# A change to a kernel

A Trainium2 kernel in raw Bass. Each change is traced through the code before it is run; then its result is given, and at the end why.

## The inputs

From the reference program:

~~~python
D_MODEL = 1024
BATCH = 1
SEQ = 256
DEPTH = 2
MLA_HEADS = 8
MLA_Q_LORA = 512
MLA_KV_LORA = 256
MLA_NOPE = 128
MLA_ROPE = 64
MLA_V = 128
ROPE_THETA = 10000.0
DIFF_HEADS = 8
DIFF_HEAD_DIM = 64
D_FF_DENSE = 2816
N_EXPERTS = 8
TOP_K = 2
D_FF_EXPERT = 3584
Q_BLOCK = 128
EPS = 1e-6
N_DENSE = (DEPTH + 1) // 2
N_MOE = DEPTH // 2
W_CQ = MLA_Q_LORA
W_CKV = MLA_KV_LORA
W_KR = MLA_ROPE
W_DQ = DIFF_HEADS * 2 * DIFF_HEAD_DIM
W_DK = DIFF_HEADS * 2 * DIFF_HEAD_DIM
W_DV = DIFF_HEADS * 2 * DIFF_HEAD_DIM
D_IN = W_CQ + W_CKV + W_KR + W_DQ + W_DK + W_DV
MLA_OUT = MLA_HEADS * MLA_V
DIFF_OUT = DIFF_HEADS * 2 * DIFF_HEAD_DIM
kernel_name = "hybrid_mla_diffattn_gated_moe_encoder"
~~~

The reference program's inputs, by name, type and shape:

~~~text
x: float32 [1, 256, 1024]
positions: int32 [1, 256]
attn_norm_g: float32 [2, 1024]
w_in: float32 [2, 1024, 3904]
w_gate: float32 [2, 1024, 2048]
mla_q_norm_g: float32 [2, 512]
mla_kv_norm_g: float32 [2, 256]
mla_w_uq: float32 [2, 512, 1536]
mla_w_ukv: float32 [2, 256, 2048]
mla_qn_nope_g: float32 [2, 128]
mla_qn_rope_g: float32 [2, 64]
mla_kn_nope_g: float32 [2, 128]
mla_kn_rope_g: float32 [2, 64]
diff_qn_g: float32 [2, 64]
diff_kn_g: float32 [2, 64]
diff_lam_q1: float32 [2, 64]
diff_lam_k1: float32 [2, 64]
diff_lam_q2: float32 [2, 64]
diff_lam_k2: float32 [2, 64]
diff_subln_g: float32 [2, 128]
w_branch_a: float32 [2, 1024, 1024]
w_branch_b: float32 [2, 1024, 1024]
w_out: float32 [2, 1024, 1024]
ffn_norm_g: float32 [2, 1024]
dense_w_gate: float32 [1, 1024, 2816]
dense_w_up: float32 [1, 1024, 2816]
dense_w_down: float32 [1, 2816, 1024]
moe_w_router: float32 [1, 1024, 8]
moe_w_gate: float32 [1, 8, 1024, 3584]
moe_w_up: float32 [1, 8, 1024, 3584]
moe_w_down: float32 [1, 8, 3584, 1024]
~~~

## The kernel

This version passes the check below. Parts that the changes do not touch are left out, as marked.

~~~python
from contextlib import ExitStack
import numpy as np
import concourse.bass as bass
from concourse import mybir
F32 = mybir.dt.float32
F32R = mybir.dt.float32r
BF16 = mybir.dt.bfloat16
U32 = mybir.dt.uint32
I32 = mybir.dt.int32
ALU = mybir.AluOpType
ACT = mybir.ActivationFunctionType
AX = mybir.AxisListType
P = 128
T = 256
TT = T // P
D = 1024
DB = D // P
DEPTH = 2
HEADS = 8
QLB, KLB = 4, 2
ROPE = 64
HALF = ROPE // 2
# ... lines 23 to 25 left out
EXPERTS = 8
EXP_CHUNKS = 3584 // 512
CAP = P
MAX_ROUNDS = -(-T // CAP)
TWO_PI_HI, TWO_PI_MID = 6.28125, 0.0019350051879882812
TWO_PI_LO = float(2 * np.pi - 6.28125 - 0.0019350051879882812)
PI_IN = 3.1415925
ROUND = 12582912.0
LAMBDA_INIT = [0.8 - 0.6 * float(np.exp(-0.3 * l)) for l in range(DEPTH)]
def columns(*parts):
    at, n = {}, 0
    for name, width in parts:
# ... lines 38 to 47 stand in the diff
PIECES = dict(cq=(0, 3), kv=(1, 2), dq0=(4, 5), dk0=(6, 7), qr=(8,), v=(9,), qn0=(10,), kn=(11,),
              dv0=(12, 13), qn1=(14,), dq1=(15, 16), dv1=(17, 18), dk1=(19, 20), g0=(21, 22), g1=(23, 24), g2=(25, 26),
              g3=(27, 28), a0=(29, 30), a1=(31, 32), b0=(33, 34), b1=(35, 36), o=(37, 38, 39, 40))
# ... lines 51 to 58 left out
PRE = 2 * ATT_PIECES + len(DENSE)
PIECE = 2048
# ... lines 61 to 70 left out
CHUNKS = ("kv", "cq", "dq0", "dk0", "qr", "qn0", "kn0", "kn1", "qn1", "dq1", "dk1")
# ... lines 72 to 77 left out
BANKS = ("proj0", "proj1", "proj2", "score0", "score1", "trans0", "trans1", "ctx")
def bank_table():
    jobs, used = {}, {b: 0 for b in BANKS}
    def put(l, bank, *names):
        for name in names:
            jobs[l, name] = (bank, used[bank])
            used[bank] += 1
    def turns(l, which):
        put(l, "trans0", which + "0")
        put(l, "score0", which + "1")
        put(l, "trans0", which + "2")
        put(l, "score1", which + "3")
    for l in range(DEPTH):
# ... lines 91 to 96 stand in the diff
        put(l, "score1", "dq0.1", "v0.1", "v1.1", "kn0.1")
        for h in range(HEADS):
            put(l, f"score{h % 2}", f"S{h}")
        for d in range(HEADS):
            put(l, "score0", f"E{d}.0")
            put(l, "score1", f"E{d}.1")
# ... lines 103 to 140 left out
JOBS, MOE_START = bank_table()
# ... lines 142 to 146 left out
def along(k, rnd, per_rnd, e=0, per_e=0):
    v = k
    for reg, per in ((rnd, per_rnd), (e, per_e)):
        v = v + reg * per if isinstance(reg, int) else reg * per + v
    return v
def first_round(rnd):
    return isinstance(rnd, int) and rnd == 0
def gran(k, rnd, e=0):
    return along(k, rnd, GRANS, e, PER_EXPERT)
def step_no(c, rnd, e=0):
    return along(c, rnd, EXPERTS * EXP_CHUNKS, e, EXP_CHUNKS)
def step_use(name, s, rnd, e=0):
# ... lines 159 to 172 stand in the diff
        def place(name, shape, at, dt=F32):
            return nc.alloc_sbuf_tensor_at(name, [P] + shape, dt, offset=at)
        top = [SBUF_AT]
        def keep(name, shape, dt=F32):
            t = place(name, shape, top[0], dt)
            n = 4
            for s in shape:
                n *= s
# ... lines 181 to 187 stand in the diff
        eps = keep("eps", [1])
        mx, nmx, sums, rcp = (keep(n, [12]) for n in ("mx", "nmx", "sums", "rcp"))
        ss, ms, ry, rq = (keep(n, [STAT_COLS]) for n in ("ss", "ms", "ry", "rq"))
        ssx, msx, epsx, rsx, rqx = (keep(n, [2 * DEPTH, TT]) for n in ("ssx", "msx", "epsx", "rsx", "rqx"))
        rt = keep("rt", [6, TT, EXPERTS])
        sc1 = keep("sc1", [8, TT])
        back = keep("back", [5, 2, TT])
        back_at = keep("back_at", [2, TT], U32)
# ... lines 196 to 201 left out
        w_next, w_now = keep("w_next", [1]), keep("w_now", [1])
        idx = keep("idx", [1], U32)
        selb = keep("selb", [TT * EXPERTS], BF16)
        x_tok = keep("x_tok", [TT, D])
# ... lines 206 to 209 left out
        base = top[0]
        K = 1024
# ... lines 212 to 223 left out
        gates = place("gates", [TT, 2 * D], base + 44 * K)
        qrT = place("qrT", [HEADS // 2, T], base + 60 * K)
        v_mla = place("v_mla", [TT, D], base + 64 * K)
        ob = place("ob", [TT, D], base + 64 * K)
        hT_hi, hT_lo = (place(n, [DB, T], base + at * K, F32R) for n, at in (("hT_hi", 72), ("hT_lo", 80)))
        obT_hi, obT_lo = (place(n, [DB, T], base + at * K, F32R) for n, at in (("obT_hi", 72), ("obT_lo", 80)))
        oaT_hi, oaT_lo = (place(n, [DB, T], base + at * K, F32R) for n, at in (("oaT_hi", 88), ("oaT_lo", 96)))
# ... lines 231 to 236 stand in the diff
        rspare = place("rspare", [512], base + 109 * K + 512)
        junk = place("junk", [D], base + 109 * K + 512, BF16)
        lamv = place("lamv", [DEPTH, 4, 64], base + 44 * K)
# ... lines 240 to 243 left out
        ang, revs = (place(n, [TT, HALF], base + at * K) for n, at in (("ang", 52), ("revs", 53)))
# ... lines 245 to 253 left out
        grow = place("grow", [D], base + 32 * K)
        y_sent = place("y_sent", [D], base + 32 * K)
        y_hi = place("y_hi", [D], base + 32 * K, F32R)
        he_hi, he_lo = (place(n, [DB, CAP], base + at * K, F32R) for n, at in (("he_hi", 84), ("he_lo", 88)))
        hidT_hi, hidT_lo = (place(n, [4, CAP], base + at * K, F32R) for n, at in (("hidT_hi", 92), ("hidT_lo", 94)))
        hidT_end = [place(n, [4, CAP], base + at * K, F32R) for n, at in (("hidT_end_hi", 84), ("hidT_end_lo", 86))]
# ... lines 260 to 265 stand in the diff
        y_lo = place("y_lo", [D], base + 108 * K, F32R)
        zeros = place("zeros", [D], base + 108 * K)
        junk_r = place("junk_r", [D], base + 84 * K, BF16)
        ps = {b: ctx.enter_context(nc.psum_tensor(f"ps_{b}", [P, 2 * T], F32)) for b in BANKS}
        full = {b: sem(f"{b}_full") for b in BANKS}
        free = {b: sem(f"{b}_free") for b in BANKS}
# ... lines 272 to 276 left out
        piece_lo = sem("piece_lo")
        hi_used = sem("hi_used")
        piece_used = sem("piece_used")
# ... lines 280 to 286 stand in the diff
        angle_ready = sem("angle_ready")
        sin_ready = sem("sin_ready")
        lam_dot = sem("lam_dot")
# ... lines 290 to 342 left out
        y_hi_ready = sem("y_hi_ready")
# ... lines 344 to 353 left out
        gran_done = sem("gran_done")
# ... lines 355 to 359 left out
        y_ready = sem("y_ready")
# ... lines 361 to 374 left out
        def zbuf_before(l, name):
# ... lines 376 to 378 left out
            before = CHUNKS[i % len(CHUNKS)]
            return JOBS[i // len(CHUNKS), "KR" if before == "kv" else before + "b"]
        def table(which, k, t, n, half=slice(0, ROPE)):
            ap = tabs[:, which, k, t, half]
            return ap.unsqueeze(1).broadcast_to((P, n, ap.shape[-1]))
# ... lines 384 to 387 left out
        def x_count(l, which):
            return {(0, 0): 0, (0, 1): 4, (1, 0): 8, (1, 1): 12}[l, which]
# ... lines 390 to 398 stand in the diff
                if g >= RAW:
# ... lines 400 to 407 stand in the diff
            for dst, src in ((lamv[:], lam_vecs), (posr[:], pos_row), (posc[:], pos_col)):
                sp.dma_start(dst, src).then_inc(pos_in, 16)
# ... lines 410 to 412 left out
            sp.wait_ge(piece_used, at + 32)
            sp.dma_start(grow[:], ffn_row).then_inc(row_in, 16)
            sp.dma_start(wr[:], w_router).then_inc(row_in, 16)
            def fill(n, src):
                sp.dma_start(w_raw[n], src).then_inc(gran_full[n], 16)
            freed = [at + 32] * 4 + [at + 36, at + 37, at + 38] + [at + 40] * 4 + [at + 39, at + 40, at + 41]
            for n in range(WS):
                sp.wait_ge(piece_used, freed[n])
                fill(n, w_exp[n])
            sp.wait_ge(htok_ready, TT)
            sp.dma_start(h_rows.rearrange("(t p) d -> p t d", p=P), htok[:]).then_inc(rows_stored, 16)
            def one(arr, i):
                return arr[bass.ds(i, 1)].rearrange("a p n -> p (a n)")
            def refill(i, rnd):
                for n in range(WS):
                    sp.wait_ge(gran_done, along(n + 1 - WS, rnd, GRANS, i, WS))
# ... lines 429 to 431 left out
            sp.wait_ge(rounds_ready, 1)
            n = sp.value_load(nrnd[0:1, 0:1], min_val=1, max_val=MAX_ROUNDS)
            with sp.If(n > 1):
# ... lines 435 to 437 left out
                for half in range(2):
                    for t in range(TT):
                        sp.wait_ge(rows_out[t][half], MAX_ROUNDS)
            for half in range(2):
                for t in range(TT):
                    cols = slice(half * 512, (half + 1) * 512)
                    sp.wait_ge(rows_out[t][half], 1)
                    sp.dma_start(out[t * P:(t + 1) * P, cols], x_tok[:, t, cols]).then_inc(out_sent, 16)
            sp.wait_ge(out_sent, TT * 2 * 16)
        @block.tensor
        def _(pe):
            owed = []
            def release(sem_):
                owed.append(sem_)
# ... lines 452 to 457 left out
            def take(bank, n):
                pe.wait_ge(free[bank], n + 1)
                return ps[bank]
            def open_(l, name):
                return take(*JOBS[l, name])
            def mm(o, lhsT, rhs, k, n):
                m = nc.tensor.matmul(o, lhsT, rhs, start=(k == 0), stop=(k == n - 1))
                if k < n - 1:
                    pay(m)
                return m
            def three(o, x_h, x_l, w_h, w_l, first, last):
                m = nc.tensor.matmul(o, x_h, w_h, start=first, stop=False)
                pay(m)
                m2 = nc.tensor.matmul(o, x_l, w_h, start=False, stop=False)
                return m2, nc.tensor.matmul(o, x_h, w_l, start=False, stop=last)
            def product(l, job, g, t, x, k0, nk, w, c0=0, pitch=None, first=False, last=False, ends=False):
                bank, n = JOBS[l, job]
                o = take(bank, n) if first else ps[bank]
                x_h, x_l = x
# ... lines 477 to 483 left out
                if last:
                    m.then_inc(full[bank], 1)
# ... lines 486 to 491 left out
            def turn(l, job, srcs):
# ... lines 493 to 495 left out
                    m = nc.tensor.transpose(o[:, b * P:(b + 1) * P], src, c_("ident"))
                    if b < len(srcs) - 1:
                        pay(m)
                m.then_inc(full[bank], 1)
            def warm(l, job, n):
                bank, k = JOBS[l, job]
                o = take(bank, k)
                for i in range(n):
                    m = nc.tensor.transpose(o[:, 0:P], c_("ident"), c_("ident"))
# ... lines 505 to 510 stand in the diff
                if l == 0 and name == "x":
                    pe.wait_ge(x_in[min(j, 2)], 16)
# ... lines 513 to 516 left out
                turn(l, f"{name}{j}", blocks_of(x_tok, (2 * j, 2 * j + 1)))
# ... lines 518 to 527 left out
            def attention(l):
# ... lines 529 to 535 left out
                def first_piece():
                    for part, ready in enumerate((first_lo, piece_lo)):
                        pe.wait_ge(ready, 1)
                        pe.wait_ge(h_ready, 2 * part + 2)
                        for t in range(TT):
                            product(l, f"cq.{t}", at, t, h, 2 * part, 2, 512, 2 * part * 512, first=part == 0,
                                    ends=part == 1 and t == TT - 1)
# ... lines 543 to 559 left out
                def pair_scores(u):
# ... lines 561 to 567 left out
                    for q in range(TT):
                        for v, o, r in pair:
                            m = mm(o[:, q * T:(q + 1) * T], qrT[r, v // 2, q * P:(q + 1) * P], krT[r, :], TT + q, 4)
                            if q == TT - 1:
                                m.then_inc(full[JOBS[l, f"S{v}"][0]], 1)
                def scores(u):
                    d = u - HEADS
                    pe.wait_ge(operand, nth(OPERANDS, l, f"dk{d // 4}b"))
                    for c in range(2):
                        bank, _ = JOBS[l, f"E{d}.{c}"]
# ... lines 578 to 581 left out
                        m.then_inc(full[bank], 1)
# ... lines 583 to 590 left out
                def weigh(u):
                    pe.wait_ge(probT_ready, l * 2 * HEADS + u + 1)
                    o = open_(l, f"C{u}")
                    if u < HEADS:
                        pe.wait_ge(value, nth(VALUES, l, f"v{u // 4}.1"))
                        for k in range(TT):
                            m = mm(o[:, 0:T], blk(v_mla[:, k], u), probT[:, u % 2, k], k, TT)
                    else:
                        d = u - HEADS
                        pe.wait_ge(value, nth(VALUES, l, f"dv{d // 4}.1"))
                        for q in range(TT):
                            for k in range(TT):
                                m = mm(o[:, q * P:(q + 1) * P], probT[:, u % 2, k, q * P:(q + 1) * P],
                                       blk(v_diff[:, k], d), k, TT)
# ... lines 605 to 611 stand in the diff
                    proj("cq", 0, 0)
                    turn_x(l, "x", 2)
                    turn_x(l, "x", 3)
# ... lines 615 to 708 left out
                def out_(part, c, t):
# ... lines 710 to 712 left out
                    product(l, f"o{c}.{t}", g, t, mgT, 4 * part, 4, 512, first=part == 0, last=part == 1,
                            ends=t == TT - 1)
# ... lines 715 to 729 left out
            def dense(l):
                def in_(m, c, part, t):
# ... lines 732 to 734 left out
                    if c < FF_CHUNKS - 1:
                        product(l, f"ff{m}{c}.{t}", g, t, h, 4 * part, 4, 512, first=part == 0, last=part == 1,
                                ends=t == TT - 1)
# ... lines 738 to 787 left out
            def route(l):
# ... lines 789 to 801 left out
                m.then_inc(full["trans1"], 1)
# ... lines 803 to 806 left out
                E = EXPERTS
# ... lines 808 to 810 left out
                mm(o[:, 2 * E:4 * E], ranks[:, 1], selb[:, 0:2 * E], 0, 1).then_inc(full["proj2"], 1)
            def gather(bank_value):
                pe.wait_ge(rows_gained, 1)
                pe.wait_ge(gather_ready, 1)
                for half, bank in enumerate(("ctx", "trans1")):
# ... lines 816 to 820 left out
                    m.then_inc(full[bank], 1)
            def turn_rows(number, bank_value):
                pe.wait_ge(herow_in, number)
                for half, bank in enumerate(("ctx", "trans1")):
# ... lines 825 to 827 left out
                        m = nc.tensor.transpose(o[:, b * CAP:(b + 1) * CAP], herow[:, c:c + P], c_("ident"))
                    m.then_inc(full[bank], 1)
            def slot_columns(ready, value):
                pe.wait_ge(weights_ready, ready)
                o = take("proj2", value)
                for t in range(TT):
                    m = mm(o[:, 0:2], G[:, t], pair[:, t], t, TT)
                m.then_inc(full["proj2"], 1)
            def scatter_matrix(value):
                o = take("proj2", value)
                for t in range(TT):
                    m = nc.tensor.transpose(o[:, t * P:(t + 1) * P], G[:, t], c_("ident"))
# ... lines 840 to 847 stand in the diff
                    m = nc.tensor.matmul(o, a_hi, w_h, start=first, stop=False)
                    if owed:
                        m.then_inc(owed.pop(0), 1)
                    nc.tensor.matmul(o, a_lo, w_h, start=False, stop=False)
                    return nc.tensor.matmul(o, a_hi, w_l, start=False, stop=last)
                def granule(k, e):
                    pe.wait_ge(gran_lo, gran(k + 1, rnd, e))
                    return w_hi[k % HS][:], w_low[k % WS]
                def project(m_, s, e):
                    o = take(f"proj{m_}", step_use(f"proj{m_}", s, rnd, e))
                    for half in range(2):
                        if m_ == 0 and s % EXP_CHUNKS == 0:
                            pe.wait_ge(he_ready, along(2 * (s // EXP_CHUNKS) + half + 1, rnd, 2 * EXPERTS, e, 2))
                        h, lo_ = granule(first_gran(s) + 2 * m_ + half, e)
# ... lines 862 to 865 left out
                        if half == 0:
                            m.then_inc(gran_done, 1)
                    m.then_inc(full[f"proj{m_}"], 1)
# ... lines 869 to 871 left out
                def turn(s, e):
                    pe.wait_ge(hid_ready, step_use("hid", s + 1, rnd, e))
                    o = take("trans0", step_use("trans0", s, rnd, e))
                    for f in range(4):
                        m = nc.tensor.transpose(o[:, f * CAP:(f + 1) * CAP], hid_e[:, f * P:(f + 1) * P], c_("ident"))
                        if owed and f < 3:
                            m.then_inc(owed.pop(0), 1)
                    m.then_inc(full["trans0"], 1)
                def down(s, k0, e):
                    c = s % EXP_CHUNKS
                    if c == 0:
                        for b in range(2):
# ... lines 884 to 889 stand in the diff
                            turn(s + 1, e)
                        order = [(k, b) for k in range(2) for b in range(2)]
                        if half and c == EXP_CHUNKS - 1:
                            order = [(k, b) for b in range(2) for k in range(2)]
                        for k, b in order:
                            f = half * 2 + k
                            at_ = slice(k * D + b * 512, k * D + (b + 1) * 512)
                            m = three(ps[f"score{b}"][:], x_h[:, f], x_l[:, f], h[:, at_], lo_[:, at_],
                                      c == 0 and f == 0, c == EXP_CHUNKS - 1 and f == 3)
                            if c == EXP_CHUNKS - 1 and f == 3:
                                m.then_inc(full[f"score{b}"], 1)
                        if half == 0 or c < EXP_CHUNKS - 1:
                            m.then_inc(gran_done, 1)
# ... lines 903 to 930 left out
                for s in range(2, EXP_CHUNKS):
                    step(s, last)
                    if s == 3:
                        scatter_matrix(bank_use("proj2", EXPERTS, rnd))
                down(EXP_CHUNKS - 1, first_gran(EXP_CHUNKS), last)
# ... lines 936 to 944 stand in the diff
                if l % 2 == 0:
                    dense(l)
# ... lines 947 to 956 left out
        def _(act):
            def fresh(bank, n):
                act.wait_ge(full[bank], n + 1)
                return ps[bank]
            def of(l, name):
                return fresh(*JOBS[l, name])
            def gave(l, name):
                act.drain().then_inc(free[JOBS[l, name][0]], 1)
# ... lines 965 to 990 left out
            def row_squares(l, which):
                if (l, which) == (0, 0):
                    for part in range(3):
                        act.wait_ge(x_in[part], 16)
# ... lines 995 to 1002 left out
                roots(rsx[:, n], [(ssx[:, n], rsx[:, n], D, eps[:, 0:1])]).then_inc(xs_ready, 1)
            def sums_of(l, *names):
                parts = []
# ... lines 1006 to 1019 left out
                roots(ry[:, STAT[names[0]][0]:STAT[names[-1]][1]], parts).then_inc(squared, 1)
# ... lines 1021 to 1027 left out
            def roots_of(l, name):
# ... lines 1029 to 1032 left out
                parts = []
# ... lines 1034 to 1037 left out
                roots(ry[:, a:b], parts).then_inc(squared, 1)
# ... lines 1039 to 1313 left out
            def scatter_matrix(value):
                o = fresh("proj2", value)
                A(S[:], o[:, 0:T], ACT.Copy).then_inc(scatter_ready, 1)
                act.drain().then_inc(free["proj2"], 1)
            def experts(rnd):
                def high(k, e):
                    n = k % WS
                    act.wait_ge(gran_full[n], along((k // WS + 1) * 16, rnd, GRANS // WS * 16, e, PER_EXPERT // WS * 16))
                    if k >= HS or not first_round(rnd):
                        act.wait_ge(gran_done, gran(k + 1 - HS, rnd, e))
                    A(w_hi[k % HS][:], w_raw[n], ACT.Copy).then_inc(gran_hi, 1)
                def silu_of_gate(s, e):
                    o = fresh("proj0", step_use("proj0", s, rnd, e))
                    act.wait_ge(hid_ready, step_use("hid", s, rnd, e))
                    A(silu_e[:], o[:], ACT.Silu).then_inc(silu_ready, 1)
                    act.drain().then_inc(free["proj0"], 1)
                def turned(s, e):
                    o = fresh("trans0", step_use("trans0", s, rnd, e))
                    x_h = hidT_end[0] if isinstance(e, int) and e and s == EXP_CHUNKS - 1 else hidT_hi
# ... lines 1333 to 1343 stand in the diff
                    if s:
                        high(down0, e)
                    if s == EXP_CHUNKS + 1:
# ... lines 1347 to 1368 left out
                if first_round(rnd):
                    act.wait_ge(rsx_ready, 2 * DEPTH)
# ... lines 1371 to 1379 left out
                for s in range(2, EXP_CHUNKS):
                    step(s, last, s < EXP_CHUNKS - 1)
                    if s == 3:
                        scatter_matrix(bank_use("proj2", EXPERTS, rnd))
                turned(EXP_CHUNKS - 1, last)
# ... lines 1385 to 1394 stand in the diff
                    dense(l)
                else:
# ... lines 1397 to 1399 left out
            act.wait_ge(full["trans1"], MOE_START["trans1"])
            act.wait_ge(full["proj2"], MOE_START["proj2"])
# ... lines 1402 to 1408 left out
        def _(dve):
            V = nc.vector
            def fresh(bank, n):
                dve.wait_ge(full[bank], n + 1)
                return ps[bank]
            def of(l, name):
                return fresh(*JOBS[l, name])
            def gave(l, name):
                dve.drain().then_inc(free[JOBS[l, name][0]], 1)
# ... lines 1418 to 1421 left out
            def lo(g):
# ... lines 1423 to 1426 left out
                V.tensor_tensor(low[g % RAW][:, 0:w], raw[g % RAW][:, 0:w], high[g % HIGH][:, 0:w].bitcast(F32),
                                ALU.subtract).then_inc(piece_lo, 1)
# ... lines 1429 to 1432 left out
            def turned_x(l, name, j):
# ... lines 1434 to 1436 left out
                for b in range(2):
                    k = 2 * j + b
                    V.scalar_tensor_tensor(hT_lo[:, k], o[:, b * T:(b + 1) * T],
                                           g_(l, "ffn" if which else "attn", k), hT_hi[:, k].bitcast(F32),
                                           ALU.mult, ALU.subtract).then_inc(h_ready, 1)
# ... lines 1442 to 1513 left out
            def turned_lat(l, job, at, n):
                o = of(l, job)
                dve.wait_ge(lat_hi_ready, l * (KLB + QLB) + at + n)
                for b in range(n):
                    i = at + b
                    gain = g_(l, "kv_lat", i) if i < KLB else g_(l, "q_lat", i - KLB)
                    V.scalar_tensor_tensor(lat_lo[:, i], o[:, b * T:(b + 1) * T], gain, lat_hi[:, i].bitcast(F32),
                                           ALU.mult, ALU.subtract).then_inc(lat_ready, 1)
# ... lines 1522 to 1528 left out
                V.tensor_copy(pair[:, :, 1], c_("row_no"))
                for t in range(TT):
                    V.tensor_scalar(ang[:, t], c_("inv_freq"), poscf[:, t:t + 1], None, ALU.mult)
# ... lines 1532 to 1566 left out
            def attention(l):
                at = ATT_AT[l]
                def top(u):
# ... lines 1570 to 1578 left out
                    slope = c_("slope")[:, d:d + 1]
                    for c in range(2):
                        o = of(l, f"E{d}.{c}")
                        V.scalar_tensor_tensor(dprob[:, d % 2, c].rearrange("p a b -> p (a b)"),
                                               dist[:].rearrange("p a b -> p (a b)"), slope, o[:], ALU.mult, ALU.add)\
                            .then_inc(free[f"score{c}"], 1)
# ... lines 1585 to 1707 left out
                def low_ob(j):
                    o = of(l, f"ob{j}")
                    dve.wait_ge(ob_hi_ready, l * DB + 2 * j + 2)
                    for b in range(2):
                        k = 2 * j + b
                        V.scalar_tensor_tensor(obT_lo[:, k], o[:, b * T:(b + 1) * T], g_(l, "sub"),
                                               obT_hi[:, k].bitcast(F32), ALU.mult, ALU.subtract).then_inc(ob_ready, 1)
# ... lines 1715 to 1769 left out
            def first_low(k):
                dve.wait_ge(gran_hi, k + 1)
                V.tensor_tensor(w_low[k], w_raw[k], w_hi[k][:].bitcast(F32), ALU.subtract).then_inc(gran_lo, 1)
# ... lines 1773 to 1829 left out
            def route(l):
# ... lines 1831 to 1834 left out
                E = EXPERTS
# ... lines 1836 to 1863 left out
                        V.scalar_tensor_tensor(sc[:, t], src[:, t], sc1[:, m_, t:t + 1], c_("first_wins"),
                                               ALU.is_equal, ALU.mult)
# ... lines 1866 to 1869 left out
                        V.tensor_scalar(onehot[:, t], c_("first_wins"), sc1[:, f_, t:t + 1], None, ALU.is_equal)
# ... lines 1871 to 1873 left out
                dve.drain().then_inc(free["trans1"], 1)
# ... lines 1875 to 1897 left out
            def count_rounds(l):
                E = EXPERTS
# ... lines 1900 to 1913 left out
                    m = V.tensor_scalar(G[:, t], c_("slot_no"), slots_of[:, t, bass.ds(e, 1)], None, ALU.is_equal)
# ... lines 1915 to 1922 left out
                    m = V.tensor_scalar(G[:, t], c_("slot_no"), slots_of[:, t, 0:1], rsx[:, n, t:t + 1], ALU.is_equal,
                                        ALU.mult)
# ... lines 1925 to 1932 left out
            def slot_columns(value):
                o = fresh("proj2", value)
                V.tensor_copy(idx[:], o[:, 1:2]).then_inc(idx_ready, 1)
                V.tensor_copy(w_next[:], o[:, 0:1])
                dve.drain().then_inc(free["proj2"], 1)
            def weights_on():
# ... lines 1939 to 1951 stand in the diff
                    h = he_hi[:, half * 4:half * 4 + 4].rearrange("p a b -> p (a b)")
                    m = V.tensor_tensor(he_lo[:, half * 4:half * 4 + 4].rearrange("p a b -> p (a b)"),
                                        ps[bank][:], h.bitcast(F32), ALU.subtract)
                    m.then_inc(he_ready, 1)
                    dve.drain().then_inc(free[bank], 1)
# ... lines 1957 to 1962 left out
                        V.tensor_tensor(rt[:, 5, t], onehot[:, t], c_("first_wins"), ALU.mult)
# ... lines 1964 to 1983 left out
            def add_back(n, number):
                dve.wait_ge(back_in, number(16 * (n + 1)))
                t = n // 2
                V.tensor_tensor(x_tok[:, t], x_tok[:, t], herow[:], ALU.add).then_inc(back_added, 1)
                dve.drain()
            def experts(rnd):
# ... lines 1990 to 1993 left out
                def turned(s, e):
                    dve.wait_ge(hidT_hi_ready, step_no(s + 1, rnd, e))
                    x_h, x_l = hidT_end if isinstance(e, int) and e and s == EXP_CHUNKS - 1 else (hidT_hi, hidT_lo)
# ... lines 1997 to 1999 left out
                    dve.drain().then_inc(free["trans0"], 1)
                def hidden(s, e):
# ... lines 2002 to 2004 left out
                    dve.drain().then_inc(free["proj1"], 1)
                def step(s, e, more_steps=True):
# ... lines 2007 to 2009 left out
                    if s == EXP_CHUNKS + 1:
                        dve.wait_ge(y_hi_ready, along(2, rnd, 2 * EXPERTS, e, 2))
# ... lines 2012 to 2064 left out
                for s in range(2, EXP_CHUNKS):
                    step(s, last, s < EXP_CHUNKS - 1)
                    if s > 2:
                        add_back(s - 3, lambda n: along(n, rnd, 2 * TT * 16))
# ... lines 2069 to 2076 stand in the diff
                place8 = slots_of[:, :, 0:EXPERTS]
# ... lines 2078 to 2087 stand in the diff
                    dense(l)
                else:
                    route(l)
# ... lines 2091 to 2096 left out
        def _(pool):
            G_ = nc.gpsimd
            def tables(l):
                a, _ = CONST["rope_g"]
# ... lines 2101 to 2126 left out
            for l in range(DEPTH):
# ... lines 2128 to 2134 left out
                pool.wait_ge(full[bank], n + 1)
# ... lines 2136 to 2160 left out
            def gather_rows(rnd, e):
                pool.wait_ge(idx_ready, along(1, rnd, EXPERTS, e, 1))
                pool.wait_ge(he_ready, along(0, rnd, 2 * EXPERTS, e, 2))
                G_.indirect_dma_start(herow[:], None, h_rows, bass.IndirectOffsetOnAxis(ap=idx[:, 0:1], axis=0))\
                    .then_inc(herow_in, 16)
            def store_rows(rnd, e):
                pool.wait_ge(y_hi_ready, along(2 * e + 2, rnd, 2 * EXPERTS))
                pool.dma_start(y_rows[e * CAP:(e + 1) * CAP, :], y_sent[:]).then_inc(y_stored, 16)
            def fetch_back(rnd):
                pool.wait_ge(back_ready, along(1, rnd, 1))
                pool.wait_ge(he_ready, along(2 * EXPERTS, rnd, 2 * EXPERTS))
                pool.wait_ge(y_stored, along(16 + 16 * STORED, rnd, 16 * STORED))
                for n in range(2 * TT):
                    t, k = n // 2, n % 2
                    if n:
                        pool.wait_ge(back_added, along(n, rnd, 2 * TT))
# ... lines 2177 to 2180 left out
            for e in range(1, EXPERTS):
                gather_rows(0, e)
                if e == 1:
                    G_.memset(zeros[0:1, :], 0.0).then_inc(zeros_set, 1)
                    pool.wait_ge(zeros_set, 1)
                    pool.dma_start(y_rows[ZERO_ROW:ZERO_ROW + 1, :], zeros[0:1, :]).then_inc(y_stored, 16)
# ... lines 2187 to 2190 left out
            with pool.If(n > 1):
                with pool.Fori(1, n) as rnd:
                    pool.wait_ge(back_added, along(0, rnd, 2 * TT))
                    for e in range(EXPERTS):
                        gather_rows(rnd, e)
# ... lines 2196 to 2207 stand in the diff
    put("row_no", p[:, None] + P * np.arange(TT))
    put("first_wins", np.arange(EXPERTS, 0, -1)[None])
    freq = np.float32(10000.0) ** (-np.arange(HALF, dtype=np.float32) / np.float32(HALF))
    put("inv_freq", freq[None])
    put("slope", -(2.0 ** -(np.arange(1, HEADS + 1))) * (1 / DIFF_SCALE))
    put("rope_g", np.stack([f["mla_qn_rope_g"], f["mla_kn_rope_g"]], axis=1).reshape(1, -1))
    return c
def layout(a):
    f = {k: np.asarray(v) for k, v in a.items()}
    L = DEPTH
# ... lines 2218 to 2222 left out
        return cols(np.concatenate([v, v], axis=1))
    gains = np.concatenate([cols(f["attn_norm_g"]), cols(f["ffn_norm_g"]), cols(f["mla_q_norm_g"]),
                            cols(f["mla_kv_norm_g"]), cols(f["mla_qn_nope_g"]), cols(f["mla_kn_nope_g"]),
                            twice(f["diff_qn_g"]), twice(f["diff_kn_g"]), cols(f["diff_subln_g"])], axis=2)
    lam = np.stack([f["diff_lam_q1"], f["diff_lam_k1"], f["diff_lam_q2"], f["diff_lam_k2"]], axis=1)
    w_pre = np.zeros((PRE, P, PIECE), np.float32)
    def put(g, w):
        w = w.reshape(P, -1)
        w_pre[g, :, 0:w.shape[1]] = w
# ... lines 2232 to 2260 left out
    w_router = kp(f["moe_w_router"][0]).reshape(P, -1)
    E, C = EXPERTS, EXP_CHUNKS
    g, u = (np.moveaxis(kp(f[n][0]).reshape(E, P, 2, 4, C, 512), (4, 2), (1, 2)).reshape(E * C, 2, P, GRAN)
            for n in ("moe_w_gate", "moe_w_up"))
    d = f["moe_w_down"][0].reshape(E * C, 2, 2, P, D).transpose(0, 1, 3, 2, 4).reshape(E * C, 2, P, GRAN)
    stream = [g[0], u[0]]
    for n in range(1, E * C):
        stream += [g[n], u[n], d[n - 1]]
# ... lines 2269 to 2276 stand in the diff
    from concourse.bass_utils import run_bass_kernel_spmd
    nc = bacc.Bacc("TRN2", target_bir_lowering=False, num_devices=1)
    arrays = {f"in_{k}": np.ascontiguousarray(v) for k, v in layout(inputs).items()}
    args = [nc.dram_tensor(k, v.shape, mybir.dt.from_np(v.dtype), kind="ExternalInput").ap() for k, v in arrays.items()]
    out = nc.dram_tensor("out_rows", (T, D), F32, kind="ExternalOutput").ap()
    h_rows = nc.dram_tensor("h_rows", (T, D), F32).ap()
    y_rows = nc.dram_tensor("y_rows", (ZERO_ROW + 1, D), F32).ap()
# ... lines 2284 to 2286 left out
~~~

## The check

Each version is built for the chip and then run in the instruction-level simulator with its race detector on. The run must end, and the outputs must be finite and agree with the reference within bounds. A version can fail by a data race, a semaphore race, a deadlock, NaN or inf, wrong values, a read of memory that it has not written, or a refusal by the build. The simulator fills memory that was never written with NaN and refuses most reads of bytes that still belong to an earlier tile.

## Change 1, to the kernel above

~~~diff
--- before.py
+++ after.py
@@ -38,10 +38,10 @@
         at[name] = (n, n + width)
         n += width
     return at, n
-CONST, CONST_COLS = columns(("ident", P), ("slope", HEADS), ("inv_freq", HALF), ("rope_g", DEPTH * 2 * ROPE),
-                            ("before", P), ("ones", P), ("slot_no", CAP), ("first_wins", EXPERTS), ("row_no", TT))
 GAIN, GAIN_COLS = columns(("attn", DB), ("ffn", DB), ("q_lat", QLB), ("kv_lat", KLB), ("qn", 1), ("kn", 1),
                           ("dq", 1), ("dk", 1), ("sub", 1))
+CONST, CONST_COLS = columns(("ident", P), ("gains", DEPTH * GAIN_COLS), ("slope", HEADS), ("inv_freq", HALF), ("rope_g", DEPTH * 2 * ROPE),
+                            ("before", P), ("ones", P), ("slot_no", CAP), ("first_wins", EXPERTS), ("row_no", TT))
 STAT, STAT_COLS = columns(("kv", TT), ("kr", TT), ("cq", TT), ("dq0", 16), ("dk0", 16), ("qr", 16), ("qn0", 8),
                           ("kn0", 8), ("kn1", 8), ("qn1", 8), ("dq1", 16), ("dk1", 16), ("ob", 16))
 GROUP = dict(kv=256, kr=64, cq=512, dq0=64, dk0=64, qr=64, qn0=128, kn0=128, kn1=128, qn1=128, dq1=64, dk1=64, ob=128)
@@ -91,6 +91,8 @@
         turns(l, "x")
         put(l, "proj0", "cq.0", "qr.0", "kn1.0")
         put(l, "proj1", "cq.1", "qr.1", "kn1.1")
+        if l == 0:
+            put(l, "proj2", "blank")
         put(l, "proj2", "kv.0", "dk0.0", "qn0.0", "dv0.0")
         put(l, "ctx", "kv.1", "dk0.1", "qn0.1", "dv0.1", *(f"C{u}" for u in range(2 * HEADS)), "b0.1", "o1.0")
         put(l, "score0", "dq0.0", "v0.0", "v1.0", "kn0.0")
@@ -159,14 +161,15 @@
     return step_no(MOE_START.get(name, 0) + s, rnd, e)
 def first_gran(s):
     return 6 * s - 2 if s else 0
-MOE_USES = dict(ctx=(10, 1), trans1=(10, 1), proj2=(9, 1), score0=(8, 1), score1=(8, 1))
+MOE_USES = dict(ctx=(9, 1), trans1=(9, 1), proj2=(10, 1), score0=(9, 1), score1=(8, 1))
+COMBINED = ((("ctx", EXPERTS), ("trans1", EXPERTS)), (("score0", EXPERTS), ("proj2", EXPERTS + 1)))
 STORED = EXPERTS - 1
 ZERO_ROW = STORED * CAP
 def bank_use(bank, k, rnd, e=0):
     per_rnd, per_e = MOE_USES[bank]
     return along(MOE_START[bank] + k, rnd, per_rnd, e, per_e)
 SBUF_AT = 16512
-def build(nc, x_rows, pos_row, pos_col, const, gains, lam_vecs, w_pre, ffn_row, w_router, w_exp, out, h_rows, y_rows):
+def build(nc, x_rows, pos_row, pos_col, const, lam_vecs, w_pre, ffn_row, w_router, w_exp, out, h_rows, y_rows):
     with ExitStack() as ctx:
         def sem(name):
             return ctx.enter_context(nc.semaphore(name))
@@ -181,7 +184,7 @@
             top[0] += -(-n // 32) * 32
             return t
         cst = keep("cst", [CONST_COLS])
-        gn = keep("gn", [DEPTH, GAIN_COLS])
+        gn = cst[:, CONST["gains"][0]:CONST["gains"][1]].rearrange("p (l g) -> p l g", l=DEPTH)
         lams = keep("lams", [DEPTH, 8])
         poscf = keep("poscf", [TT])
         marks = keep("marks", [8])
@@ -231,6 +234,7 @@
         mgT_hi, mgT_lo = (place(n, [DB, T], base + at * K, F32R) for n, at in (("mgT_hi", 88), ("mgT_lo", 96)))
         lat_hi, lat_lo = (place(n, [KLB + QLB, T], base + at * K, F32R) for n, at in (("lat_hi", 88), ("lat_lo", 96)))
         krT = place("krT", [T], base + 104 * K)
+        blank = place("blank", [P], base + 104 * K)
         dist = place("dist", [TT, T], base + 105 * K)
         tabs = place("tabs", [2, 2, TT, ROPE], base + 107 * K)
         cs = place("cs", [2, TT, HALF], base + 109 * K)
@@ -260,6 +264,7 @@
         silu_e, hid_e = place("silu_e", [4 * P], base + 96 * K), place("hid_e", [4 * P], base + 98 * K)
         G = place("G", [TT, CAP], base + 100 * K)
         S = place("S", [T], base + 102 * K, F32R)
+        S32 = place("S32", [T], base + 102 * K)
         htok = place("htok", [TT, D], base + 104 * K)
         ranks = place("ranks", [2, P], base + 76 * K, BF16)
         herow = place("herow", [D], base + 104 * K)
@@ -280,7 +285,7 @@
         ident_in = sem("ident_in")
         x_in = [sem(f"x_in{n}") for n in range(3)]
         const_in = sem("const_in")
-        gains_in = sem("gains_in")
+        blank_set = sem("blank_set")
         pos_in = sem("pos_in")
         row_in = sem("row_in")
         eps_set = sem("eps_set")
@@ -390,9 +395,10 @@
         block = ctx.enter_context(nc.Block())
         @block.sync
         def _(sp):
-            a, b = CONST["ident"]
+            a, b = CONST["ident"][0], CONST["gains"][1]
             sp.dma_start(cst[:, a:b], const[:, a:b]).then_inc(ident_in, 16)
             rows = x_rows.rearrange("(t p) d -> p t d", p=P)
+            sp.dma_start(x_tok[:, :, 256:512], rows[:, :, 256:512]).then_inc(x_in[1], 16)
             sp.dma_start(raw[0][:, 0:PIECE // 2], w_pre[0, :, 0:PIECE // 2]).then_inc(first_full, 16)
             sp.dma_start(raw[0][:, PIECE // 2:], w_pre[0, :, PIECE // 2:]).then_inc(piece_full[0], 16)
             def load(g):
@@ -400,8 +406,8 @@
                     sp.wait_ge(piece_used, g - RAW + 1)
                 w = width(g)
                 sp.dma_start(raw[g % RAW][:, 0:w], w_pre[g, :, 0:w]).then_inc(piece_full[g % RAW], 16)
+            sp.dma_start(x_tok[:, :, 512:], rows[:, :, 512:]).then_inc(x_in[2], 16)
             load(1)
-            sp.dma_start(x_tok[:, :, 512:], rows[:, :, 512:]).then_inc(x_in[2], 16)
             load(2)
             load(3)
             sp.dma_start(cst[:, b:], const[:, b:]).then_inc(const_in, 16)
@@ -505,6 +511,14 @@
                     if i == n - 2:
                         m.then_inc(full[bank], 1)
                 m.then_inc(free[bank], 1)
+            def multiply_blank(n, ends=False):
+                bank, _ = JOBS[0, "blank"]
+                for i in range(n):
+                    m = nc.tensor.matmul(ps[bank][:, 0:P], blank[:], blank[:], start=True, stop=True)
+                    if ends and i == n - 2:
+                        m.then_inc(full[bank], 1)
+                if ends:
+                    m.then_inc(free[bank], 1)
             def blocks_of(rows, blocks):
                 return [rows[:, t, k * P:(k + 1) * P] for k in blocks for t in range(TT)]
             def turn_x(l, name, j):
@@ -605,7 +619,9 @@
                     m.then_inc(full["ctx"], 1)
                 if l == 0:
                     turn_x(l, "x", 0)
+                    multiply_blank(4)
                     turn_x(l, "x", 1)
+                    multiply_blank(16, True)
                     first_piece()
                 else:
                     pe.wait_ge(h_ready, h_count(l, 0, 4))
@@ -840,8 +856,12 @@
                 m.then_inc(full["proj2"], 1)
             def combine(t, half, bank, value):
                 o = take(bank, value)
-                for n, y in enumerate((y_hi, y_lo)):
-                    m = mm(o[:], S[:, t * P:(t + 1) * P], y[:, half * 512:(half + 1) * 512], n, 2)
+                c = slice(half * 512, (half + 1) * 512)
+                if half == 0:
+                    for n, y in enumerate((y_hi, y_lo)):
+                        m = mm(o[:], S[:, t * P:(t + 1) * P], y[:, c], n, 2)
+                else:
+                    m = mm(o[:], S32[:, t * P:(t + 1) * P], y_sent[:, c], 0, 1)
                 m.then_inc(full[bank], 1)
             def experts(rnd):
                 def three(o, a_hi, a_lo, w_h, w_l, first, last):
@@ -884,6 +904,19 @@
                             take(f"score{b}", bank_use(f"score{b}", s // EXP_CHUNKS, rnd, e))
                     pe.wait_ge(hid_turned, step_no(s + 1, rnd, e))
                     x_h, x_l = hid_parts(s, e)
+                    if isinstance(e, int) and e and c == EXP_CHUNKS - 1:
+                        parts = [granule(k0 + half, e) for half in range(2)]
+                        for b in range(2):
+                            for f in range(4):
+                                h, lo_ = parts[f // 2]
+                                at_ = slice(f % 2 * D + b * 512, f % 2 * D + (b + 1) * 512)
+                                m = three(ps[f"score{b}"][:], x_h[:, f], x_l[:, f], h[:, at_], lo_[:, at_],
+                                          False, f == 3)
+                                if b and f == 1:
+                                    m.then_inc(gran_done, 1)
+                            m.then_inc(full[f"score{b}"], 1)
+                        release(gran_done)
+                        return
                     for half in range(2):
                         h, lo_ = granule(k0 + half, e)
                         if half and isinstance(e, int) and e and s == EXP_CHUNKS - 2:
@@ -936,9 +969,15 @@
                 settle()
                 pe.wait_ge(scatter_ready, along(1, rnd, 1))
                 for half in range(2):
-                    pe.wait_ge(y_ready, along(1 + half, rnd, 2))
-                    for t, bank in enumerate(("ctx", "trans1")):
-                        combine(t, half, bank, bank_use(bank, EXPERTS + half, rnd))
+                    if half == 0:
+                        pe.wait_ge(y_ready, along(1, rnd, 1))
+                    else:
+                        pe.wait_ge(y_hi_ready, along(2 * EXPERTS, rnd, 2 * EXPERTS))
+                    for t, (bank, k) in enumerate(COMBINED[half]):
+                        combine(t, half, bank, bank_use(bank, k, rnd))
+            pe.wait_ge(blank_set, 1)
+            open_(0, "blank")
+            multiply_blank(12)
             pe.wait_ge(ident_in, 16)
             for l in range(DEPTH):
                 attention(l)
@@ -1333,11 +1372,11 @@
                     A(x_h[:].rearrange("p a b -> p (a b)"), o[:], ACT.Copy).then_inc(hidT_hi_ready, 1)
                 def outputs(e):
                     act.wait_ge(y_stored, along(16, rnd, 16 * STORED, e, 16))
-                    y = y_hi if isinstance(e, int) else y_sent
                     for b in range(2):
+                        y = y_hi if isinstance(e, int) and b == 0 else y_sent
                         o = fresh(f"score{b}", bank_use(f"score{b}", 0, rnd, e))
                         A(y[:, b * 512:(b + 1) * 512], o[:], ACT.Identity, scale=w_now[:, 0:1]).then_inc(y_hi_ready, 1)
-                        if not isinstance(e, int):
+                        if not isinstance(e, int) or b:
                             act.drain().then_inc(free[f"score{b}"], 1)
                 def step(s, e, more_steps=True):
                     down0, next0 = first_gran(s) + 4, first_gran(s + 1)
@@ -1385,10 +1424,8 @@
                 outputs(last)
             rows = x_rows.rearrange("(t p) d -> p t d", p=P)
             nc.scalar.dma_start(x_tok[:, :, 0:256], rows[:, :, 0:256]).then_inc(x_in[0], 16)
-            nc.scalar.dma_start(gn[:], gains).then_inc(gains_in, 16)
-            nc.scalar.dma_start(x_tok[:, :, 256:512], rows[:, :, 256:512]).then_inc(x_in[1], 16)
             act.preload_act_table_set(exp_ln)
-            act.wait_ge(gains_in, 16)
+            act.wait_ge(ident_in, 16)
             for l in range(DEPTH):
                 attention(l)
                 if l % 2 == 0:
@@ -1939,13 +1976,11 @@
                 V.tensor_copy(w_now[:], w_next[:])
                 dve.drain()
             def low_outputs(number):
-                for b in range(2):
-                    dve.wait_ge(y_hi_ready, number(b + 1))
-                    half = slice(b * 512, (b + 1) * 512)
-                    m = V.scalar_tensor_tensor(y_lo[:, half], ps[f"score{b}"][:], w_now[:, 0:1],
-                                               y_hi[:, half].bitcast(F32), ALU.mult, ALU.subtract)
-                    m.then_inc(y_ready, 1)
-                    dve.drain().then_inc(free[f"score{b}"], 1)
+                dve.wait_ge(y_hi_ready, number(1))
+                half = slice(0, 512)
+                V.scalar_tensor_tensor(y_lo[:, half], ps["score0"][:], w_now[:, 0:1], y_hi[:, half].bitcast(F32),
+                                       ALU.mult, ALU.subtract).then_inc(y_ready, 1)
+                dve.drain().then_inc(free["score0"], 1)
             def gathered(value, halves=(0, 1)):
                 for half, bank in zip(halves, (("ctx", "trans1")[h] for h in halves)):
                     dve.wait_ge(he_hi_ready, value(half + 1))
@@ -2069,8 +2104,8 @@
                 turned(EXP_CHUNKS - 1, last)
                 low_outputs(lambda n: along(n, rnd, 2 * EXPERTS, last, 2))
                 for half in range(2):
-                    for t, bank in enumerate(("ctx", "trans1")):
-                        o = fresh(bank, bank_use(bank, EXPERTS + half, rnd))
+                    for t, (bank, k) in enumerate(COMBINED[half]):
+                        o = fresh(bank, bank_use(bank, k, rnd))
                         a = x_tok[:, t, half * 512:(half + 1) * 512]
                         V.tensor_tensor(a, a, o[:], ALU.add).then_inc(rows_out[t][half], 1)
                         dve.drain().then_inc(free[bank], 1)
@@ -2078,10 +2113,11 @@
                 dve.drain()
                 V.tensor_scalar(place8, place8, float(-CAP), None, ALU.add)
                 dve.drain()
+            V.memset(blank[:], 0.0).then_inc(blank_set, 1)
             V.memset(eps[:], EPS).then_inc(eps_set, 1)
             for n, s in enumerate(free.values()):
                 V.memset(marks[:, n:n + 1], 0.0).then_inc(s, 1)
-            dve.wait_ge(gains_in, 16)
+            dve.wait_ge(ident_in, 16)
             for l in range(DEPTH):
                 attention(l)
                 if l % 2 == 0:
@@ -2196,12 +2232,13 @@
                         if e:
                             store_rows(rnd, e - 1)
                     fetch_back(rnd)
-def constants(f):
+def constants(f, gains):
     c = np.zeros((P, CONST_COLS), np.float32)
     def put(name, a):
         c[:, CONST[name][0]:CONST[name][1]] = a
     p = np.arange(P)
     put("ident", np.eye(P))
+    put("gains", gains.reshape(P, -1))
     put("ones", 1.0)
     put("before", p[:, None] < p[None, :])
     put("slot_no", np.arange(CAP)[None])
@@ -2269,8 +2306,8 @@
     w_exp = np.concatenate(stream + [d[E * C - 1]], axis=0)
     pos = f["positions"]
     return dict(
-        x_rows=f["x"][0], pos_row=np.repeat(pos, P, axis=0), pos_col=pos.reshape(TT, P).T, const=constants(f),
-        gains=gains, lam_vecs=np.broadcast_to(lam[None], (P, L, 4, 64)), w_pre=w_pre,
+        x_rows=f["x"][0], pos_row=np.repeat(pos, P, axis=0), pos_col=pos.reshape(TT, P).T, const=constants(f, gains),
+        lam_vecs=np.broadcast_to(lam[None], (P, L, 4, 64)), w_pre=w_pre,
         ffn_row=np.broadcast_to(f["ffn_norm_g"][1][None], (P, D)), w_router=w_router, w_exp=w_exp)
 def kernel(**inputs):
     import concourse.bacc as bacc
~~~

### Trace

1. Hunks, in order.
- The gains move into `CONST` after `ident`.
- Job `blank` takes one use of `proj2`.
- `MOE_USES` and `COMBINED` re-bank the combines. `build` loses an argument, and `gn` becomes a view of `cst`.
- `blank` is placed at 104K and `S32` over `S`. Semaphore `gains_in` goes and `blank_set` comes.
- SP now loads `x_in[1]`, and the DMA order changes.
- PE gains `multiply_blank`, an fp32 combine for half 1, a reordered last `down`, and new waits on `y_hi_ready`.
- ACT `outputs` frees `score1` and writes `y_sent` for b = 1. DVE `low_outputs` covers only half 0.
- DVE sets `blank`. The host fills the gains.

2. Gains. `GAIN_COLS` = 8+8+4+2+1+1+1+1+1 = 27, and it is now defined before its use. `ident` is columns 0:128 and `gains` is 128:182. SP sends `cst[:, 0:182]` under `ident_in` and `cst[:, 182:]` under `const_in`. ACT and DVE wait `ident_in` 16 where they waited `gains_in`. The host `gains` has the gain columns on axis 2 and filled `[P, DEPTH, 27]`, so `gains.reshape(P, -1)` matches `"p (l g) -> p l g"`. The dictionary order (const, lam_vecs, w_pre) equals the signature. Both the bytes and their arrival are covered for the printed readers.

3. Space. `cst` was 818 columns, 3272 bytes padded to 3296, and `gn` was 216 padded to 224. It is now 872 columns, 3488 bytes exactly. The base falls by 32 bytes and keeps its alignment.

4. x loads. `x_in[0]` comes from ACT, `x_in[1]` and `x_in[2]` from SP. Each has its own semaphore and one increment of 16, and the three column ranges are disjoint. PE waits `x_in[min(j, 2)]`. Nothing depends on the queue.

5. Are the blank counts on `proj2` right? DVE's first marks give free = 1. `open_(0,"blank")` has use 0 and waits 1. The calls with 12 and 4 products increment nothing. `multiply_blank(16, True)` increments full at i = 14 (full = 1) and free at i = 15 (free = 2). `kv.0` is now use 1 and waits free 2, and its reader waits full 2. The blank needs no reader. The increment of free by PE comes after DVE's, because PE waited for that one. Other `proj2` jobs shift by the table, and ACT's wait on `MOE_START["proj2"]` counts the same jobs if that table derives from `used`; that line is left out.

6. Who writes `blank`, and who shares its bytes? `V.memset(blank[:], 0.0).then_inc(blank_set, 1)` fills all 128 fp32 columns, and PE waits for 1. Both operands are SBUF fp32 [128,128], and the output is 128 fp32 columns of one bank, which is legal. The range is 104K to 104.5K, over `krT` (104K to 105K). `krT` holds the rotated latent key, whose source is the `kv` product, issued by PE after the last blank product. The Trainium skill's TensorE page says MATMULs complete in program order, so a reader released by `full` of the later job finds the blank reads done. `herow` and `htok` belong to the MoE phase. Some placements (lines 212 to 223 and 240 to 243) are left out, so an early tenant there cannot be excluded or shown.

7. MoE counts. For `ctx` and `trans1`: experts take uses 0 to 7 and the combine takes 8, so 9 per round. For `proj2`: slot columns 0 to 7, scatter 8, combine 9, so 10. For `score0`: experts 0 to 7, combine 8, so 9. `score1` has 8. `MOE_USES` states exactly 9, 9, 10, 9, 8. `COMBINED` gives ctx 8, trans1 8, score0 8, proj2 9. PE and DVE both walk it in that order.

8. Frees. Experts with a register e free both score banks on ACT. For the last expert, ACT skips b = 0 and frees b = 1; DVE frees `score0` once after reading it. So score0 gets 8 plus the DVE free after the combine, 9, and score1 gets 8. Can the two engines' increments of `score0` free be confused? PE's take for the combine needs the previous one, and the following increment needs the combine's full, so they are ordered.

9. Is `score0` overwritten early? The combine in `score0` does `take`, needing DVE's free after the drained read. ACT's read of `score0` precedes `y_hi_ready`, which DVE waits as `number(1)`. ACT may read `score1` while DVE reads `score0`; those are different banks.

10. Half 1 operands. `y_sent[:, 512:1024]` is written in fp32 by ACT for b = 1 (`y` is `y_sent` there). PE waits `y_hi_ready` at 16 in round 0, which eight experts times two reach only after that write. In round 1 the wait is 32. `S32` reads the bytes of `S`, covered by `scatter_ready`. The scatter entries stay what the F32R copy made, and fp32 by fp32 with 512 columns is one bank. The half needs no low part, so `y_lo` columns 512 and up are unread.

11. Half 0: `y_ready` now rises by one per round, and PE waits 1 + rnd. `y_hi` 0:512 is written by ACT for b = 0, and `y_lo` 0:512 by DVE.

12. A removed wait: DVE no longer waits for the second `y_hi_ready`. Could `w_now` be replaced while ACT reads it for b = 1? DVE next waits for full of ctx, trans1, then score0 and proj2. The last two come from PE after `y_hi_ready` 16, hence after ACT's read, if `weights_on` follows the combines. The next round's weights come after this round. This closes by that chain.

13. Last `down`. It is entered for e = 7, s = 6, c = 6. Order: b = 0 f 0,1,2,3, then b = 1 f 0,1,2,3. The slice for f = 3, b = 1 is 1536:2048, inside the 2048-column granule. `start` is False, since c = 6; `stop` is at f = 3. Full goes up once per bank. The first granule is last read at b = 1, f = 1, where `gran_done` rises; the second is released after all products and `settle()` pays it. That is two increments for two granules. `three` attaches owed increments to its first matmul, while `m` is the third, so none collides.

14. Does holding two granules deadlock? High of the second needs `gran_done` at k0+2-HS. With no increment owed by the preceding step, k0 is reached on entry. HS is left out. The `turn(s + 1, e)` hook is for s = 5 only, so the early return does not skip it.

15. Next-round reuse: ACT overwrites `y_sent` after a later `full["score0"]`, which PE signals after its combines. `S` is rewritten after the later `full["proj2"]`. Both are ordered by PE's in-order completion.

16. Forecast: no fault is shown. The riskiest new access is the fp32 read of `y_sent` half 1, closed by `pe.wait_ge(y_hi_ready, along(2 * EXPERTS, rnd, 2 * EXPERTS))`. What remains open is an unseen tenant at 104K and the value of HS. A pass is expected.

Verdict before the run: it passes the check (chance of passing: 85 in 100).

### Result

The version read memory that it had not written, or went out of bounds.

~~~text
RuntimeError: Attempt to read data for sbuf tensor S32_186 (id: 143) accessed memory that's potentially conflicting with
  - S_185 (line 177, 
~~~

## Trying a fix

The message refuses a read through `S32_186` (id 143) because its bytes conflict with `S_185`; "line 177" belongs to the `S_185` entry, and the text is cut there. `S` and `S32` are separate allocations at `base + 102 * K`. ACT fills the range with `A(S[:], ...)`, and nothing writes `S32`. The new half 1 branch of `combine` then reads `S32[:, t * P:(t + 1) * P]`. `scatter_ready` orders that read but does not make the bytes `S32`'s own. The repair can read `S` itself as fp32: `bitcast(F32)`, as the kernel already does for `y_hi`, keeps the tensor and the fp32 product, so the second allocation can go. The other shared pair agrees: half 0 is written and read as `y_hi`, half 1 as `y_sent`.

~~~diff
--- before.py
+++ after.py
@@ -265,5 +265,4 @@
         G = place("G", [TT, CAP], base + 100 * K)
         S = place("S", [T], base + 102 * K, F32R)
-        S32 = place("S32", [T], base + 102 * K)
         htok = place("htok", [TT, D], base + 104 * K)
         ranks = place("ranks", [2, P], base + 76 * K, BF16)
@@ -862,5 +861,5 @@
                         m = mm(o[:], S[:, t * P:(t + 1) * P], y[:, c], n, 2)
                 else:
-                    m = mm(o[:], S32[:, t * P:(t + 1) * P], y_sent[:, c], 0, 1)
+                    m = mm(o[:], S[:, t * P:(t + 1) * P].bitcast(F32), y_sent[:, c], 0, 1)
                 m.then_inc(full[bank], 1)
             def experts(rnd):
~~~

Half 1 now reads the tensor that ACT wrote, with both operands still fp32 and the same bytes, so the refused access is gone. No count changes and no space is added. The remaining risk is a fault after this point that the stop hid: the half 1 read of `y_sent`, the order of the `score0` and `proj2` frees, or later rounds. Their counts recount correctly, so a pass is likely. Chance of passing: 88 in 100.

The patched version passed the check.

The run confirms that the fp32 view of `S` is accepted and that no second fault follows in the simulator; the patched version was not run on a chip. The patch only quiets the check: address, bytes, order and product stay the same. It gives up no overlap and no part of the change. No other printed place needs mending.

## Why change 1 failed

The deciding rule is that the checker assigns bytes to the tensor last written there and refuses most reads under another placed name, the read of this matmul's operand included. It comes from the check's text ("still belong to an earlier tile") and the message, not from a skill page. Before the change both halves multiplied by `S` under its own name, which satisfied the rule.

In the code the write already precedes the read, so only the checker objects. Neither version was run on a chip.

The trace in hindsight. Step 10 went wrong. It says "`S32` reads the bytes of `S`, covered by `scatter_ready`", which proves order and address but leaves ownership unasked. It assumed that two placed tensors at one offset are interchangeable to the checker.

The print was enough to raise the doubt: it shows `S32` only in its placement and in the combine, and the stated check refuses bytes of an earlier tile. The same step had traced the writer of `y_sent` by name and did not ask that of `S32`.

Step 16 called the `y_sent` read the riskiest new access; the stationary operand of the same matmul was the faulty one. Its "no fault is shown" and its forecast of a pass fell with step 10. The trace's doubts about an unseen tenant at 104K and about `HS` concern lines that the repair leaves alone, and the patched version passes.

To carry over. When a change adds a second placed tensor over existing bytes, of the same dtype or another, find, before each read under the new name, a write under that name as the last write to the bytes read. A semaphore on the old name's write does not satisfy this checker, while a `bitcast` of the written tensor does.
